# A change to a kernel

A Trainium2 kernel in raw Bass. Each change is traced through the code before it is run; then its result is given, and at the end why.

## The inputs

From the reference program:

~~~python
D_MODEL = 1024
BATCH = 1
SEQ = 512
DEPTH = 2
DEC_BATCH = 8
DEC_SEQ = 16
PAST_LEN = 256
CHUNK = 64
N_HEADS = 8
N_KV_HEADS = 2
HEAD_DIM = 64
GQA_GROUP = N_HEADS // N_KV_HEADS
ATT_WIDTH = N_HEADS * HEAD_DIM
KV_WIDTH = N_KV_HEADS * HEAD_DIM
IDX_HEADS = 8
IDX_DIM = 32
TOPK_MAX = 256
Q_BLOCK = 128
SGU_GROUPS = 4
SGU_CHUNK = 128
SGU_WIDTH = 512
SGU_GDIM = SGU_WIDTH // SGU_GROUPS
N_GROUPS = 4
EXP_PER_GROUP = 8
EXP_TOPK = 2
EXP_HIDDEN = 128
ROPE_THETA = 10000.0
EPS = 1e-6
IN_SPLITS = (ATT_WIDTH, KV_WIDTH, KV_WIDTH, IDX_HEADS * IDX_DIM, IDX_DIM, IDX_HEADS, SGU_WIDTH, SGU_WIDTH, D_MODEL, D_MODEL)
IN_OFFSETS = tuple(int(o) for o in np.cumsum(IN_SPLITS)[:-1])
IN_COLS = int(sum(IN_SPLITS))
kernel_name = 'hybrid_dsa_sgu_hmoe_stream_step'
_drawn_inputs = setup_inputs
def setup_inputs(seed: int = 0) -> dict:
    key = jax.random.key(seed)
    ks = jax.random.split(key, 23)
    def nrm(k, shape, scale):
        return scale * jax.random.normal(k, shape, jnp.float32)
    L, D = DEPTH, D_MODEL
    return {
        'x_prompt': nrm(ks[0], (BATCH, SEQ, D), 1.0),
        'x_sample': nrm(ks[1], (DEC_BATCH, DEC_SEQ, D), 1.0),
        'cache_k': nrm(ks[2], (L, DEC_BATCH, PAST_LEN, N_KV_HEADS, HEAD_DIM), 1.0),
        'cache_v': nrm(ks[3], (L, DEC_BATCH, PAST_LEN, N_KV_HEADS, HEAD_DIM), 1.0),
        'cache_kidx': nrm(ks[4], (L, DEC_BATCH, PAST_LEN, IDX_DIM), 1.0),
        'norm1': 1.0 + nrm(ks[5], (L, D), 0.02),
        'w_in': nrm(ks[6], (L, D, IN_COLS), D ** -0.5),
        'sgu_ln_g': 1.0 + nrm(ks[7], (L, SGU_WIDTH), 0.02),
        'sgu_ln_b': nrm(ks[8], (L, SGU_WIDTH), 0.02),
        'sgu_w': nrm(ks[9], (L, SGU_GROUPS, SGU_CHUNK, SGU_CHUNK), SGU_CHUNK ** -0.5),
        'sgu_b': 1.0 + nrm(ks[10], (L, SGU_GROUPS, SGU_CHUNK), 0.1),
        'w_pa': nrm(ks[11], (L, ATT_WIDTH, D), ATT_WIDTH ** -0.5),
        'w_pb': nrm(ks[12], (L, SGU_WIDTH, D), SGU_WIDTH ** -0.5),
        'w_out': nrm(ks[13], (L, D, D), D ** -0.5),
        'norm2': 1.0 + nrm(ks[14], (L, D), 0.02),
        'w_rg': nrm(ks[15], (L, D, N_GROUPS), D ** -0.5),
        'b_rg': nrm(ks[16], (L, N_GROUPS), 0.01),
        'w_re': nrm(ks[17], (L, D, N_GROUPS * EXP_PER_GROUP), D ** -0.5),
        'b_re': nrm(ks[18], (L, N_GROUPS * EXP_PER_GROUP), 0.01),
        'w_eg': nrm(ks[19], (L, N_GROUPS, EXP_PER_GROUP, D, EXP_HIDDEN), D ** -0.5),
        'w_eu': nrm(ks[20], (L, N_GROUPS, EXP_PER_GROUP, D, EXP_HIDDEN), D ** -0.5),
        'w_ed': nrm(ks[21], (L, N_GROUPS, EXP_PER_GROUP, EXP_HIDDEN, D), EXP_HIDDEN ** -0.5),
        'final_norm': 1.0 + nrm(ks[22], (D,), 0.02),
    }
def setup_inputs(seed=0):
    import zlib
    import numpy as np
    out = dict(_drawn_inputs(seed))
    spreads = {}
    factors = {'sgu_ln_b': 2.982, 'b_rg': 2.946, 'final_norm': 2.816}
    for name, (base, spread) in spreads.items():
        noise = np.random.default_rng([zlib.crc32(name.encode()), seed]).standard_normal(out[name].shape)
        drawn = base * np.exp(spread * noise) if base else spread * noise
        out[name] = jnp.asarray(drawn.astype(out[name].dtype))
    for name, factor in factors.items():
        out[name] = (out[name] * factor).astype(out[name].dtype)
    return out
~~~

## The kernel

This version passes the check below. Parts that the changes do not touch are left out, as marked.

~~~python
from contextlib import ExitStack
import numpy as np
import concourse.bass as bass
from concourse import mybir
F32, I32, U32 = mybir.dt.float32, mybir.dt.int32, mybir.dt.uint32
ALU = mybir.AluOpType
ACT = mybir.ActivationFunctionType
AX = mybir.AxisListType
P = 128
DEPTH, D = 2, 1024
SEQ, STREAMS, FRAMES, PAST = 512, 8, 16, 256
PT = SEQ // P
NT = PT + 1
ROWS = NT * P
KD = D // P
HEADS, KV, HD = 8, 2, 64
GQ = HEADS // KV
IH, ID = 8, 32
# ... lines 19 to 24 left out
K0, V0, QI0, KI0, WI0 = 512, 640, 768, 1024, 1056
QKV_W = 1064
# ... lines 27 to 29 left out
BLK = 512
TOPK_P, TOPK_S = 128, 68
KEYS = [P * (t + 1) for t in range(PT)] + [PAST + FRAMES]
MB_AT = [sum(KEYS[:t]) for t in range(NT)]
MB_W = sum(KEYS)
NEG = -3.3e38
# ... lines 36 to 46 left out
UNITS = EXPERTS + ALWAYS + 2 * REST
COLS_T = UNITS // 2
PLACES = 10
# ... lines 50 to 68 stand in the diff
EARLY = 1
PBUF = 4
SBANK = (0, 1, 6)
PROMPT_UNITS = [(t, j, g) for t in range(PT) for j in range(GQ) for g in range(KV)]
# ... lines 73 to 83 left out
def over(ap, n, axis, shape):
    return ap.unsqueeze(axis).broadcast_to(shape)
def build(nc, a, o):
    ctx = ExitStack()
    with ctx:
        def sb(name, shape):
            return ctx.enter_context(nc.sbuf_tensor(name, shape, F32))
# ... lines 91 to 94 left out
        xt = sb("xt", [P, KD, ROWS])
        qkv = sb("qkv", [P, NT, QKV_W])
        uv = sb("uv", [P, 2, NT, BLK])
# ... lines 98 to 102 left out
        scr = sb("scr", [P, 2048])
        ident = sb("ident", [P, P])
        tril = sb("tril", [P, P])
        rope_t = sb("rope_t", [P, NT, HD + ID])
        quad = sb("quad", [P, 2, P])
        pair = sb("pair", [P, 4, P])
        own = sb("own", [P, STREAMS])
        gain = sb("gain", [P, DEPTH, 2, KD])
# ... lines 111 to 117 stand in the diff
        more = sb("more", [P, 4096])
        counted = sb("counted", [P, (ALWAYS + 2 * REST) * (EXPERTS + 1)])
        ss, rs = stat[:, 0:5], stat[:, 5:10]
        mx, nmx, den, rden = (stat[:, 60 + PBUF * i:60 + PBUF * (i + 1)] for i in range(4))
        moments = stat[:, 18:28].rearrange("p (t c) -> p t c", c=2)
# ... lines 123 to 129 stand in the diff
        kis = att[:, :, :].rearrange("p a b -> p (a b)")[:, 1536:1536 + 2 * KEYS[PT]].rearrange(
            "p (s k) -> p s k", s=2)
        sgt_flat = sgt[:, :, :].rearrange("p a b -> p (a b)")
        qis = sgt_flat[:, 0:2048].rearrange("p (s h q) -> p s h q", s=2, h=IH)
        qt = sgt_flat[:, 0:2048].rearrange("p (j r) -> p j r", j=GQ)
        qts = sgt_flat[:, 0:2048].rearrange("p (s j q) -> p s j q", s=4, j=GQ)
        ki_rep = kt[:, :]
        qis_rep = mb[:, 0:1024].rearrange("p (h c d) -> p h c d", h=IH, c=4)
        kis_rep = mb[:, 1024:1152]
        ks_rep = [sgt_flat[:, 2048:2176], sgt_flat[:, 2176:2304]]
        def score(t):
            return mb[:, MB_AT[t]:MB_AT[t] + KEYS[t]]
# ... lines 142 to 167 left out
        wr = kt[:, 0:KD * 36].rearrange("p (k c) -> p k c", k=KD)
# ... lines 169 to 181 left out
        before = scr[:, 1728:1856]
# ... lines 183 to 206 left out
        xn2 = [uv[:, :, :, :].rearrange("p c t w -> p (c t w)")[:, D * t:D * (t + 1)] for t in range(NT)]
        xin = [xn2[q] for q in range(XBUF)]
        banks = [ctx.enter_context(nc.psum_tensor(f"bank{i}", [P, BLK], F32)) for i in range(8)]
# ... lines 210 to 223 left out
        x_over, y_over = sem("x_over"), sem("y_over")
        params, ln_loaded, wr_loaded = sem("params"), sem("ln_loaded"), sem("wr_loaded")
        kv_out, sguv_out = sem("kv_out"), sem("sguv_out")
# ... lines 227 to 233 stand in the diff
                 "sw_psum sw_done sg_psum sg_used sgt_psum sgt_done mg_gate mg_proj mg_sig mg_done "
# ... lines 235 to 241 stand in the diff
         sw_psum, sw_done, sg_psum, sg_used, sgt_psum, sgt_done, mg_gate, mg_proj, mg_sig, mg_done,
         mt_psum, mt_done, xo_psum, xo_done, r_psum, r_exp, r_sub, gu_psum, silu_done, h_done,
         xd_out, chosen_ready, count_psum, experts_known, onehot_ready, table_psum, table_ready,
# ... lines 245 to 268 left out
        def key_scores(eng, at):
            t = IDX_TILES[at]
            s = score(t)
            for h in range(IH):
                m = IH * at + h
                eng.wait_ge(idx_relu, m + 1)
                w = qkv[:, t, WI0 + h:WI0 + h + 1]
                r = relu_b[m % 2][:, 0:KEYS[t]]
                if h == 0:
                    ins = eng.tensor_scalar(s, r, w, None, ALU.mult)
                elif eng is nc.vector:
                    ins = eng.scalar_tensor_tensor(s, r, w, s, ALU.mult, ALU.add)
                else:
                    eng.tensor_scalar(r, r, w, None, ALU.mult).then_inc(weighted, 1)
                    eng.wait_ge(weighted, (IH - 1) * (at - 1) + h)
                    ins = eng.tensor_tensor(s, s, r, ALU.add)
                used, n = idx_use(m)
                ins.then_inc(used, 1)
                eng.wait_ge(used, n)
        @block.sync
        def _(sp):
            for l in range(DEPTH):
                sp.dma_start(gain[:, l, 0, :], a["norm1"][l].rearrange("(p k) -> p k", k=KD)).then_inc(s_gain, 16)
                sp.dma_start(gain[:, l, 1, :], a["norm2"][l].rearrange("(p k) -> p k", k=KD)).then_inc(s_gain, 16)
            for t in range(PT):
                sp.dma_start(x[:, t, :], a["x_prompt"][0, t * P:(t + 1) * P, :]).then_inc(s_x[t], 16)
            sp.dma_start(x[:, PT, :], a["x_sample"].rearrange("b t d -> (b t) d")).then_inc(s_x[PT], 16)
            with sp.Fori(0, DEPTH) as L:
                w_in = a["w_in"][L].rearrange("(p k) c -> p k c", k=KD)
                def load(u, dst, src):
                    sp.dma_start(dst, src).then_inc(slot[u % SLOTS], 16)
                def at(u):
                    return ring[:, u % SLOTS, :]
                def cols(u, c0, w=BLK):
                    load(u, at(u)[:, 0:KD * w].rearrange("p (k c) -> p k c", k=KD), w_in[:, :, c0:c0 + w])
# ... lines 304 to 311 left out
                for u in range(16):
                    if u >= SLOTS:
                        sp.wait_ge(unit_done, u - SLOTS + 1)
                    if u == PABU[0] + 1:
                        expert(0, EXPERTS * L)
                    if u == GAU[1] + 1:
                        sp.wait_ge(unit_done, VCU + 1)
                        sp.wait_ge(rows_sent, 1)
# ... lines 320 to 326 stand in the diff
                            load(u, at(u)[:, 512 + 256 * h:768 + 256 * h].rearrange("p (b d) -> p b d", b=STREAMS),
                                 a["cache_kidx"][L].rearrange("b (t p) d -> t p b d", p=P)[h])
                    elif u == UU:
# ... lines 330 to 363 left out
                for e, done in ((3, 13), (4, 14), (5, 14), (6, 15), (7, 15), (8, 16)):
                    sp.wait_ge(unit_done, done)
                    expert(e, EXPERTS * L + e)
                for t in range(NT):
                    sp.wait_ge(xn_ready, NT + t + 1)
                    sp.dma_start(xd[t * P:(t + 1) * P, :], xn2[t]).then_inc(xd_out, 16)
                sp.wait_ge(r_psum, 1)
# ... lines 371 to 380 left out
                with sp.If(sp.value_load(over_count[:, 0:1], min_val=0, max_val=OVER) != 0):
# ... lines 382 to 387 left out
                    sp.sem_inc(over_sent, 1)
# ... lines 389 to 394 left out
                for key in s_go:
                    sp.sem_inc(s_go[key], 1)
# ... lines 397 to 400 left out
            sp.dma_start(o[1].rearrange("b t d -> (b t) d"), x[:, PT, :]).then_inc(s_out, 16)
            sp.wait_ge(s_out, 16 * NT)
        @block.gpsimd
        def _(pool):
            def power(dst, src, scale, ready, n, out_sem, w=NT):
                pool.wait_ge(ready, n)
                pool.tensor_scalar(dst, src, scale, EPS, ALU.mult, ALU.add).then_inc(s_pool, 1)
                pool.wait_ge(s_pool, 1)
                pool.sem_clear(s_pool)
                pool.tensor_tensor(dst, dst, half[:, 0:w], ALU.pow).then_inc(out_sem, 1)
# ... lines 411 to 417 left out
            pool.dma_start(rope_t[:, :, :], a["rope"].rearrange("t p c -> p t c")).then_inc(s_rope, 16)
            pool.dma_start(yd[0:P, 0:HD + ID], a["rope"][0]).then_inc(y_over, 16)
# ... lines 420 to 440 left out
            pool.sem_inc(s_const, 1)
            pool.sem_clear(s_pool)
            with pool.Fori(0, DEPTH) as L:
# ... lines 444 to 446 left out
                for b in range(STREAMS):
                    q = slice(FRAMES * b, FRAMES * (b + 1))
# ... lines 449 to 454 stand in the diff
                            dst = o[2 + n][L][0, t * P:(t + 1) * P]
                            dst = dst if n == 2 else dst.rearrange("t g d -> t (g d)")
                        else:
# ... lines 458 to 471 stand in the diff
                pool.wait_ge(qk_psum, 1 + GQ)
                for g in range(KV):
                    c0 = K0 + HD * g
                    pool.tensor_copy(ks_rep[g].rearrange("p (c d) -> p c d", c=2),
                                     over(qkv[:, PT, c0:c0 + HD], 2, 1, [P, 2, HD])).then_inc(ks_rep_done, 1)
                for g in range(KV):
                    if g:
# ... lines 479 to 491 left out
                        pool.dma_start(o[8][L].rearrange("b t c -> (b t) c"), uv[:, 1, PT, :]).then_inc(sguv_out, 16)
                        pool.wait_ge(ks_psum, 7)
                    q = qkv[:, PT, 0:512].rearrange("p (j g d) -> p j g d", g=KV, j=GQ)[:, :, g, :]
                    pool.tensor_copy(qkv[:, 0:GQ, Q_REP:Q_REP + P].rearrange("p j (c d) -> p j c d", c=2),
                                     q.unsqueeze(2).broadcast_to([P, GQ, 2, HD])).then_inc(rep_done, 1)
                pool.wait_ge(kv_out, 48 * NT * L + 48 * NT)
                pool.wait_ge(sguv_out, 16 * L + 16)
                pool.sem_inc(rows_sent, 1)
                pool.wait_ge(s_psum, NAU)
# ... lines 501 to 508 stand in the diff
                def gather(b, q, landed_sem):
                    pool.tensor_copy(now[0][q], table[:, 0, bass.ds(b, 1)]).then_inc(s_pool, 1)
# ... lines 511 to 540 left out
        def _(pe):
            pe.wait_ge(s_ident, 1)
            idm = ident[:, :]
            def norm_transposes(phase, tiles):
                for t in tiles:
                    pe.wait_ge(xn_ready, NT * phase + t + 1)
                    for hf in range(2):
                        n = 2 * t + hf
                        if n >= 4:
                            pe.wait_ge(xt_done, 2 * NT * phase + n - 3)
                        for k in range(4):
                            mm = pe.transpose(banks[n % 4][:, k * P:(k + 1) * P],
                                              (xn2[t] if phase else xn[t % 2])[:, 4 * hf + k:D:KD], idm)
                        mm.then_inc(xt_psum, 1)
            with pe.Fori(0, DEPTH) as L:
# ... lines 556 to 559 left out
                def project(u, t, out, w=BLK):
                    rhs = unit(u)[:, 0:KD * w].rearrange("p (k c) -> p k c", k=KD)
                    for k in range(KD):
# ... lines 563 to 574 stand in the diff
                    w = QKV_W - KI0 if u == IU else BLK
                    mm = project(u, t, banks[4 + n % 4][:, 0:w], w)
                    mm.then_inc(proj_psum, 1)
# ... lines 578 to 584 stand in the diff
                for s in range(2):
                    for h in range(2):
                        mm = pe.transpose(banks[0][:, 256 * s + 128 * h:256 * s + 128 * h + 128],
# ... lines 588 to 596 stand in the diff
                                      ki_rep[:, t * P:(t + 1) * P], idm)
                mm.then_inc(kx_psum, 1)
                for j in range(2):
                    for t in range(PT):
                        mm = pe.transpose(banks[2 + j][:, t * P:(t + 1) * P],
                                          qkv[:, t, QI0 + P * j:QI0 + P * (j + 1)], idm)
# ... lines 603 to 608 stand in the diff
                        mm = pe.transpose(banks[1 + j][:, h * P:(h + 1) * P],
# ... lines 610 to 621 stand in the diff
                            mm = pe.matmul(out, qit[r, h // 4, t * P:(t + 1) * P], kit[r, 0:KEYS[t]],
                                           start=True, stop=True)
                        else:
# ... lines 625 to 641 stand in the diff
                        wait_unit(KCU)
                        pe.wait_ge(early_done, EARLY)
# ... lines 644 to 651 left out
                    else:
                        pe.wait_ge(ks_rep_done, g + 1)
                        mm = pe.transpose(banks[7][:, 0:P], ks_rep[g], idm)
                    mm.then_inc(ks_psum, 1)
                def stream_queries(g):
                    pe.wait_ge(ks_done, 6)
                    pe.wait_ge(rep_done, NT + 1 + g)
# ... lines 659 to 663 left out
                    if g:
                        pe.drain().then_inc(unit_done, 1)
# ... lines 666 to 692 left out
                def values(n):
# ... lines 694 to 705 left out
                    else:
                        if n == NPU + GQ - 1:
                            wait_unit(VCU)
# ... lines 709 to 720 left out
                def gate_step(t, k):
# ... lines 722 to 725 left out
                    if k < KD:
                        mm = pe.matmul(banks[7][:, :], xt[:, k, t * P:(t + 1) * P],
                                       unit(GAU[0])[:, k * BLK:(k + 1) * BLK], start=(k == 0), stop=(k == KD - 1))
                        if k == KD - 1:
                            mm.then_inc(early_psum, 1)
# ... lines 731 to 743 left out
                pe.drain().then_inc(unit_done, 1)
# ... lines 745 to 753 left out
                pe.drain().then_inc(unit_done, 1)
# ... lines 755 to 772 left out
                for n in range(2 * NT):
# ... lines 774 to 782 left out
                    if t == NT - 1:
                        mm.then_inc(unit_done, 1)
                    project(GBU[c], t, b[1][:, :]).then_inc(mg_gate, 1)
                    if t == NT - 1:
                        pe.drain().then_inc(unit_done, 1)
# ... lines 788 to 795 left out
                    if t == NT - 1:
                        pe.drain().then_inc(unit_done, 1)
                pe.wait_ge(mg_done, 2 * NT)
                for n in range(2 * NT):
                    t, hf = divmod(n, 2)
                    if n >= 4:
                        pe.wait_ge(mt_done, n - 3)
# ... lines 803 to 835 stand in the diff
                for m in range(2 * NT):
                    pe.wait_ge(onehot_ready, m + 1)
# ... lines 838 to 855 left out
                def hidden_across(z):
                    pe.transpose(banks[7][:, 0:P], hidden[z], idm).then_inc(ht_psum, 1)
# ... lines 858 to 917 left out
        def _(act):
            def squares(t, junk, done):
                act.activation(junk, x[:, t, :], ACT.Square, accum_out=ss[:, t:t + 1]).then_inc(done, 1)
            def rows(phase, t):
                if phase == 0 and t >= 2:
                    act.wait_ge(xt_psum, 2 * (t - 1))
                act.activation(xn2[t] if phase else xn[t % 2], x[:, t, :], ACT.Copy,
                               scale=rs[:, t:t + 1]).then_inc(xn_ready, 1)
            for t in range(NT):
                act.wait_ge(s_x[t], 16)
                squares(t, xt_flat[:, D * t:D * (t + 1)], s_squares)
            act.wait_ge(s_roots, 1)
            with act.Fori(0, DEPTH) as L:
# ... lines 931 to 954 stand in the diff
                    act.activation(dst, banks[1 + i][:, :], ACT.Copy).then_inc(kx_done, 1)
                act.wait_ge(kx_psum, 5)
                for c in range(4):
                    r = slice(ID * c, ID * c + ID)
# ... lines 959 to 964 stand in the diff
                        act.wait_ge(idx_psum, m + 1)
# ... lines 966 to 976 stand in the diff
                    if step < 2:
                        ins = act.activation(qkv[:, 2 * step:2 * step + 2, SK0[g]:SK0[g] + PAST],
                                             banks[7][:, :].rearrange("p (s k) -> p s k", s=2), ACT.Copy)
# ... lines 980 to 990 left out
                def probs_out(n):
                    t = ATT_UNITS[n][0]
                    act.wait_ge(pt_psum, n + 1)
                    if n >= PBUF:
                        act.wait_ge(pv_done, n - PBUF + 1 if n < NPU + GQ else NPU + 1)
                    w = KEYS[t] if t < PT else 3 * P
                    act.activation(probs_t[n % PBUF][:, 0:w], banks[2 + n % 2][:, 0:w], ACT.Copy).then_inc(pt_done, 1)
                def tile_out(t):
                    act.wait_ge(o_psum, t + 1)
                    act.activation(att[:, :, t * P:(t + 1) * P],
                                   banks[4 + t % 2][:, :].rearrange("p (j q) -> p j q", j=GQ), ACT.Copy).then_inc(o_done, 1)
                exps(0)
                for n in range(NAU):
                    if n in GATE_STEPS and GATE_STEPS[n][1] == KD:
                        t = GATE_STEPS[n][0]
                        act.wait_ge(early_psum, t + 1)
                        act.activation(early_gate[t], banks[7][:, :], ACT.Sigmoid).then_inc(early_done, 1)
# ... lines 1008 to 1017 left out
                for m in range(2):
                    act.wait_ge(sw_psum, m + 1)
                    act.activation(scr[:, 512 * m:512 * m + 512], banks[6 + m][:, :], ACT.Copy).then_inc(sw_done, 1)
                for t in range(NT):
                    act.wait_ge(sgt_psum, t + 1)
                    act.activation(sgt[:, :, t * P:(t + 1) * P],
                                   banks[4 + t % 4][:, :].rearrange("p (g q) -> p g q", g=SG), ACT.Copy).then_inc(sgt_done, 1)
# ... lines 1025 to 1031 left out
                    ins.then_inc(mg_sig, 1)
                for n in range(2 * NT):
                    t, hf = divmod(n, 2)
# ... lines 1035 to 1047 stand in the diff
                    act.activation(v, v, ACT.Exp).then_inc(r_exp, 1)
                act.wait_ge(table_ready, 1)
                def silu(b, z):
                    act.wait_ge(gu_psum, b + 1)
                    act.activation(hidden[z], banks[2 + z][:, 0:P], ACT.Silu).then_inc(silu_done, 1)
                def across_out(b, z):
                    act.wait_ge(ht_psum, b + 1)
                    act.activation(hidden_t[z], banks[7][:, 0:P], ACT.Copy).then_inc(ht_ready, 1)
# ... lines 1056 to 1076 left out
                for t in range(NT):
                    act.wait_ge(x_new, t + 1)
                    squares(t, xt_flat[:, D * t:D * (t + 1)], sq_done)
                next_layer(act, "act")
            for t in range(NT):
                act.activation(x[:, t, :], x[:, t, :], ACT.Copy, scale=rs[:, t:t + 1]).then_inc(s_fin_x, 1)
        @block.vector
        def _(dve):
            V = nc.vector
            count = [0]
            def then(ins):
                count[0] += 1
                ins.then_inc(dve_chain, 1)
                dve.wait_ge(dve_chain, count[0])
            def rows_transposed(phase, t, L):
                for hf in range(2):
                    n = 2 * t + hf
                    dve.wait_ge(xt_psum, 2 * NT * phase + n + 1)
                    V.tensor_tensor(xt[:, 4 * hf:4 * hf + 4, t * P:(t + 1) * P],
                                    banks[n % 4][:, :].rearrange("p (k q) -> p k q", k=4),
                                    gain[:, bass.ds(L, 1), phase, 4 * hf:4 * hf + 4].rearrange("p l k -> p (l k)").unsqueeze(2).broadcast_to([P, 4, P]),
                                    ALU.mult).then_inc(xt_done, 1)
            def rotate(t, c0, heads, d, table):
                h2 = d // 2
# ... lines 1101 to 1108 stand in the diff
                    ins = V.tensor_tensor(t2[:, :, z, :], src[:, :, 1 - z, :], over(sin, heads, 1, bc), ALU.mult)
                then(ins)
                V.tensor_tensor(src[:, :, 0, :], t1[:, :, 0, :], t2[:, :, 0, :], ALU.subtract)
                then(V.tensor_tensor(src[:, :, 1, :], t1[:, :, 1, :], t2[:, :, 1, :], ALU.add))
            def select(tiles):
                last = {t: count[0] for t in tiles}
                def step(t, make, *args, **kwargs):
                    dve.wait_ge(dve_chain, last[t])
                    make(*args, **kwargs).then_inc(dve_chain, 1)
                    count[0] += 1
                    last[t] = count[0]
                for r in range(TOPK_P // 8):
                    turn = [(t, score(t), bests[i], TOPK_P if t < PT else TOPK_S) for i, t in enumerate(tiles)]
                    turn = [u for u in turn if 8 * r < u[3]]
                    for t, s, best, k in turn:
                        step(t, V.max, best, s)
                    for t, s, best, k in turn:
                        if k - 8 * r < 8:
                            step(t, V.memset, best[:, k - 8 * r:8], SEL)
                    for t, s, best, k in turn:
                        step(t, V.match_replace, out=s, in_to_replace=best, in_values=s, imm_value=SEL)
                for t in tiles:
                    step(t, V.tensor_scalar, score(t), score(t), SEL, OFF, ALU.not_equal, ALU.mult)
                dve.wait_ge(dve_chain, count[0])
# ... lines 1133 to 1145 left out
            def dispatch(L):
# ... lines 1147 to 1151 left out
                V.nop().then_inc(chosen_ready, 1)
                dve.wait_ge(wr_loaded, 48 * L + 48)
# ... lines 1154 to 1175 left out
                src, dst, step = need, scan_a, 1
                while step < EXPERTS:
                    V.tensor_copy(dst[:, 0:step], src[:, 0:step])
                    then(V.tensor_tensor(dst[:, step:], src[:, step:], src[:, :EXPERTS - step], ALU.add))
                    src, dst, step = dst, (scan_b if dst is scan_a else scan_a), 2 * step
# ... lines 1181 to 1201 left out
                V.nop().then_inc(experts_known, 1)
# ... lines 1203 to 1209 left out
                V.nop().then_inc(table_ready, 1)
# ... lines 1211 to 1215 left out
            with dve.Fori(0, DEPTH) as L:
                count[0] = 0
                for t in range(NT):
                    rows_transposed(0, t, L)
# ... lines 1220 to 1232 stand in the diff
                        ins = V.tensor_tensor(qis[:, s, 4 * j:4 * j + 4, :],
                                              banks[1 + j][:, :].rearrange("p (h q) -> p h q", h=4),
                                              over(quad[:, s, :], 4, 1, [P, 4, P]), ALU.mult)
                    ins.then_inc(qis_done, 1)
                V.memset(score(0)[:, :], 0.0).then_inc(dve_chain, 1)
# ... lines 1238 to 1259 stand in the diff
                        then(V.bn_aggr(moments[:, t, :], bns))
                    if i == 2 * NT - 1:
                        V.nop().then_inc(ln_stat, 1)
                def masked_logits(n):
                    t = ATT_UNITS[n][0]
                    if n in QUERIES_AT:
                        g = QUERIES_AT[n]
                        dve.wait_ge(ks_psum, 7 + g)
                        for s in range(4):
                            V.tensor_tensor(qts[:, s, :, :], banks[7][:, :].rearrange("p (j q) -> p j q", j=GQ),
                                            over(pair[:, s, :], GQ, 1, [P, GQ, P]), ALU.mult).then_inc(qts_done, 1)
# ... lines 1271 to 1300 left out
                dve.wait_ge(slot[SU % SLOTS], landed(SU))
# ... lines 1302 to 1319 left out
                for n in range(2 * NT):
# ... lines 1321 to 1324 left out
                    t1 = scr[:, 1024 * (n % 2):1024 * (n % 2) + 512]
                    t2 = scr[:, 1024 * (n % 2) + 512:1024 * (n % 2) + 1024]
                    V.tensor_tensor(t1, early_gate[n] if n < EARLY else t1, b[2][:, :], ALU.mult)
                    then(V.tensor_tensor(t2, t2, b[3][:, :], ALU.mult))
                    if n == 2 * NT - 1:
# ... lines 1330 to 1345 stand in the diff
                    V.memset(r_, NEG)
                V.memset(ones, 1.0)
                then(V.tensor_scalar(before, tril[:, :], -1.0, 1.0, ALU.mult, ALU.add))
                dve.wait_ge(r_psum, 1)
# ... lines 1350 to 1371 left out
                V.tensor_tensor(e8, l8, m8e[:, :, 0:1].broadcast_to([P, NT, NE]), ALU.subtract).then_inc(r_sub, 1)
# ... lines 1373 to 1398 left out
                for t in range(NT):
# ... lines 1400 to 1405 left out
                    ins.then_inc(x_new, 1)
# ... lines 1407 to 1443 left out
~~~

## The check

Each version is built for the chip and then run in the instruction-level simulator with its race detector on. The run must end, and the outputs must be finite and agree with the reference within bounds. A version can fail by a data race, a semaphore race, a deadlock, NaN or inf, wrong values, a read of memory that it has not written, or a refusal by the build. The simulator fills memory that was never written with NaN and refuses most reads of bytes that still belong to an earlier tile.

## Change 1, to the kernel above

~~~diff
--- before.py
+++ after.py
@@ -50,19 +50,20 @@
 XBUF = 4
 MAGIC = 12582912.0
 BELOW = 0.4921875
-NORM2 = ((0, NT - 2), (NT - 2, NT - 1), (NT - 1, NT))
 YBUF = 2
 AT_TABLE = 1220
 AT_OVER = AT_TABLE + 2 * COLS_T
 AT_WIDE = AT_OVER + ALWAYS + 2 * REST + 1 + 2 * XBUF
 assert AT_WIDE + 3 * COLS_T <= sum(KEYS)
 NOWHERE = 1e6
-(QU, KU, IU, UU, VU, KCU, VCU, SU) = range(8)
+(KU, IU, QU, VU, UU, KCU, VCU, SU) = range(8)
 GAU, GBU, PABU = (8, 11), (9, 12), (10, 13)
 OUTU = (14, 15)
 IDX_TILES = (3, 1, 2, 4)
-HEAD_JOBS = range(3 * NT, 3 * NT + 2)
-TAIL_JOBS = {1: range(3 * NT + 2, 3 * NT + 5), 3: range(3 * NT + 5, 5 * NT)}
+PROJ_JOBS = [(u, t) for u in (KU, IU, QU, VU, UU) for t in range(NT)]
+IDX_AT = 2 * NT + 3
+IDX_PART = 4
+LAST_JOBS = IDX_AT + len(IDX_TILES) * (IH // IDX_PART)
 UNIT_DMAS = {u: 1 for u in range(16)} | {IU: 3, KCU: 4, VCU: 2, PABU[0]: 4, PABU[1]: 4}
 def landed(u):
     return 16 * sum(UNIT_DMAS[v] for v in range(u + 1) if v % SLOTS == u % SLOTS)
@@ -111,7 +112,7 @@
         rbias = sb("rbias", [P, NG + EXPERTS])
         sbias = sb("sbias", [P, 2, SG])
         corner = sb("corner", [P, SG, FRAMES])
-        stat = sb("stat", [P, 92])
+        stat = sb("stat", [P, 100])
         over_sum = stat[0:1, 57:58]
         over_past = stat[0:1, 58:59].bitcast(I32)
         over_new = stat[0:1, 59:60]
@@ -123,7 +124,7 @@
         lrs = stat[:, 28:33]
         half = stat[:, 33:38]
         bns = stat[:, 38:44]
-        bests = [stat[:, c:c + 8] for c in (44, 76, 84)]
+        bests = [stat[:, c:c + 8] for c in (44, 76, 84, 92)]
         var_e = stat[:, 52:57]
         qit = att[:, :, :].rearrange("p a b -> p (a b)")[:, 0:1024].rearrange("p (j r) -> p j r", j=2)
         kit = att[:, :, :].rearrange("p a b -> p (a b)")[:, 1024:1536]
@@ -227,7 +228,7 @@
         first = sem("arrived")
         arrived = first
         slot = [sem(f"slot{i}") for i in range(SLOTS)]
-        names = ("early_psum early_done idx_used_pool weighted ks_rep_done score_done unit_done rows_sent sq_done x_new rs_ready xn_ready "
+        names = ("early_psum early_done idx_used_pool weighted ks_rep_done score_done turned_idx unit_done rows_sent sq_done x_new rs_ready xn_ready "
                  "xt_psum xt_done proj_psum proj_free rope_done rep_done kx_psum kx_done qis_done idx_psum "
                  "idx_relu idx_used qk_psum qk_done s_psum p_raw p_exp p_ready pt_psum pt_done "
                  "pv_done o_psum o_done ks_psum ks_done qts_done ln_stat ln_rs ln_done swm_ready "
@@ -235,7 +236,7 @@
                  "mt_psum mt_done xo_psum xo_done r_psum r_exp r_sub gu_psum silu_done h_done "
                  "xd_out chosen_ready count_psum experts_known onehot_ready table_psum table_ready "
                  "xin_psum xin_ready ht_psum ht_ready turn over_free over_sent over_w y_ready y_psum dve_chain act_chain").split()
-        (early_psum, early_done, idx_used_pool, weighted, ks_rep_done, score_done, unit_done, rows_sent, sq_done, x_new, rs_ready, xn_ready,
+        (early_psum, early_done, idx_used_pool, weighted, ks_rep_done, score_done, turned_idx, unit_done, rows_sent, sq_done, x_new, rs_ready, xn_ready,
          xt_psum, xt_done, proj_psum, proj_free, rope_done, rep_done, kx_psum, kx_done, qis_done, idx_psum,
          idx_relu, idx_used, qk_psum, qk_done, s_psum, p_raw, p_exp, p_ready, pt_psum, pt_done,
          pv_done, o_psum, o_done, ks_psum, ks_done, qts_done, ln_stat, ln_rs, ln_done, swm_ready,
@@ -320,7 +321,7 @@
                         expert(1, EXPERTS * L + 1)
                         expert(2, EXPERTS * L + 2)
                     if u in (QU, KU):
-                        cols(u, u * BLK)
+                        cols(u, (QU, KU).index(u) * BLK)
                     elif u == IU:
                         cols(u, KI0, QKV_W - KI0)
                         for h in range(2):
@@ -449,6 +450,16 @@
                     pool.dma_start(sbias[q, 1, :], a["sgu_b"][L][:, 0:FRAMES].rearrange("g i -> i g")).then_inc(params, 16)
                     pool.dma_start(corner[q, :, :], a["sgu_w"][L][:, 0:FRAMES, 0:FRAMES].rearrange("g i j -> i g j")).then_inc(params, 16)
                 for t in range(NT):
+                    pool.wait_ge(turned_idx, t + 1)
+                    dst = ki_rep[:, t * P:(t + 1) * P] if t < PT else kis_rep
+                    if t == PT:
+                        pool.tensor_copy(qis_rep[:, :, :, :],
+                                         qkv[:, t, QI0:KI0].rearrange("p (h d) -> p h d", h=IH).unsqueeze(2).broadcast_to([P, IH, 4, ID]))
+                    pool.tensor_copy(dst.rearrange("p (c d) -> p c d", c=4),
+                                     over(qkv[:, t, KI0:KI0 + ID], 4, 1, [P, 4, ID])).then_inc(rep_done, 1)
+                key_scores(pool, 1)
+                pool.sem_inc(score_done, 1)
+                for t in range(NT):
                     pool.wait_ge(rope_done, t + 1)
                     for c0, w, n in ((K0, P, 0), (V0, P, 1), (KI0, ID, 2)):
                         if t < PT:
@@ -458,14 +469,6 @@
                             dst = o[5 + n][L]
                             dst = dst.rearrange("b t d -> (b t) d") if n == 2 else dst.rearrange("b t g d -> (b t) (g d)")
                         pool.dma_start(dst, qkv[:, t, c0:c0 + w]).then_inc(kv_out, 16)
-                    dst = ki_rep[:, t * P:(t + 1) * P] if t < PT else kis_rep
-                    if t == PT:
-                        pool.tensor_copy(qis_rep[:, :, :, :],
-                                         qkv[:, t, QI0:KI0].rearrange("p (h d) -> p h d", h=IH).unsqueeze(2).broadcast_to([P, IH, 4, ID]))
-                    pool.tensor_copy(dst.rearrange("p (c d) -> p c d", c=4),
-                                     over(qkv[:, t, KI0:KI0 + ID], 4, 1, [P, 4, ID])).then_inc(rep_done, 1)
-                key_scores(pool, 1)
-                pool.sem_inc(score_done, 1)
                 pool.wait_ge(unit_done, SU - SLOTS + 1)
                 pool.dma_start(ln_g, a["sgu_ln_g"][L].partition_broadcast(P)).then_inc(ln_loaded, 16)
                 pool.dma_start(ln_b, a["sgu_ln_b"][L].partition_broadcast(P)).then_inc(ln_loaded, 16)
@@ -501,8 +504,8 @@
                 pool.dma_start(wr[:, :, 0:NG], a["w_rg"][L].rearrange("(p k) c -> p k c", k=KD)).then_inc(wr_loaded, 16)
                 pool.dma_start(wr[:, :, NG:], a["w_re"][L].rearrange("(p k) c -> p k c", k=KD)).then_inc(wr_loaded, 16)
                 pool.dma_start(ids, a["ids"]).then_inc(wr_loaded, 16)
-                for t0, t1 in NORM2:
-                    power(rs[:, t0:t1], ss[:, t0:t1], 1.0 / D, sq_done, t1, rs_ready, t1 - t0)
+                for t in range(NT):
+                    power(rs[:, t:t + 1], ss[:, t:t + 1], 1.0 / D, sq_done, t + 1, rs_ready, 1)
                 pool.wait_ge(table_ready, 1)
                 pool.wait_ge(xd_out, 16 * NT)
                 pool.wait_ge(r_psum, 1)
@@ -563,12 +566,11 @@
                         mm = pe.matmul(out, xt[:, k, t * P:(t + 1) * P], rhs[:, k, :],
                                        start=(k == 0), stop=(k == KD - 1))
                     return mm
-                jobs = [(u, t) for u in (QU, KU, IU, UU, VU) for t in range(NT)]
                 def proj_job(n):
-                    u, t = jobs[n]
+                    u, t = PROJ_JOBS[n]
                     if t == 0:
                         wait_unit(u)
-                    if u == QU:
+                    if u == KU:
                         pe.wait_ge(xt_done, 2 * t + 2)
                     if n >= 4:
                         pe.wait_ge(proj_free, n - 3)
@@ -578,7 +580,7 @@
                     if t == NT - 1 and u != IU:
                         pe.drain().then_inc(unit_done, 1)
                 norm_transposes(0, range(NT))
-                for n in range(3 * NT):
+                for n in range(2 * NT):
                     proj_job(n)
                 pe.wait_ge(xt_done, 2 * NT)
                 kidx = unit(IU)[:, 512:1024].rearrange("p (h s c) -> p h s c", h=2, s=2)
@@ -588,9 +590,9 @@
                                           kidx[:, h, s, :], idm)
                 mm.then_inc(kx_psum, 1)
                 pe.drain().then_inc(unit_done, 1)
-                for n in HEAD_JOBS:
+                for n in range(2 * NT, IDX_AT - 1):
                     proj_job(n)
-                pe.wait_ge(rope_done, NT)
+                pe.wait_ge(turned_idx, NT)
                 pe.wait_ge(rep_done, NT)
                 for t in range(PT):
                     mm = pe.transpose(banks[1][:, t * P:(t + 1) * P],
@@ -603,6 +605,7 @@
                     mm.then_inc(kx_psum, 1)
                 pe.wait_ge(kx_done, 1)
                 pe.transpose(banks[0][:, 0:P], kis_rep, idm).then_inc(kx_psum, 1)
+                proj_job(IDX_AT - 1)
                 for j in range(2):
                     pe.wait_ge(kx_done, 2 + j)
                     for h in range(4):
@@ -610,12 +613,15 @@
                                           qis_rep[:, 4 * j + h, :, :].rearrange("p c d -> p (c d)"), idm)
                     mm.then_inc(kx_psum, 1)
                 pe.wait_ge(kx_done, 5)
-                pe.wait_ge(qis_done, 2)
                 for at, t in enumerate(IDX_TILES):
+                    if t == PT:
+                        pe.wait_ge(qis_done, 2)
                     for h in range(IH):
                         m = IH * at + h
                         if m >= 4:
                             pe.wait_ge(idx_relu, m - 3)
+                        elif m in (1, 2):
+                            pe.wait_ge(qis_done, m)
                         out = banks[m % 4][:, 0:KEYS[t]]
                         if t < PT:
                             r = slice(ID * (h % 4), ID * (h % 4) + ID)
@@ -625,17 +631,23 @@
                             for s in range(2):
                                 mm = pe.matmul(out, qis[:, s, h, :], kis[:, s, :], start=(s == 0), stop=(s == 1))
                         mm.then_inc(idx_psum, 1)
-                    for n in TAIL_JOBS.get(at, ()):
-                        proj_job(n)
+                        if h % IDX_PART == IDX_PART - 1:
+                            proj_job(IDX_AT + m // IDX_PART)
                 pe.wait_ge(idx_relu, IH * len(IDX_TILES))
+                pe.wait_ge(rope_done, NT)
                 for t in range(PT):
                     mm = pe.transpose(banks[0][:, t * P:(t + 1) * P], qkv[:, t, K0:K0 + P], idm)
                 mm.then_inc(qk_psum, 1)
+                for j in range(GQ):
+                    if j == GQ - 1:
+                        proj_job(LAST_JOBS)
+                        pe.wait_ge(qk_done, 1)
+                    for t in range(PT):
+                        mm = pe.transpose(banks[(1 + j) % 4][:, t * P:(t + 1) * P], qkv[:, t, j * P:(j + 1) * P], idm)
+                    mm.then_inc(qk_psum, 1)
+                for n in range(LAST_JOBS + 1, 5 * NT):
+                    proj_job(n)
                 pe.wait_ge(proj_free, 5 * NT)
-                for j in range(GQ):
-                    for t in range(PT):
-                        mm = pe.transpose(banks[4 + j][:, t * P:(t + 1) * P], qkv[:, t, j * P:(j + 1) * P], idm)
-                    mm.then_inc(qk_psum, 1)
                 pe.wait_ge(qk_done, 1 + GQ)
                 def stream_keys(g, step):
                     if g == 0 and step == 0:
@@ -803,33 +815,33 @@
                     for k in range(4):
                         mm = pe.transpose(banks[n % 4][:, k * P:(k + 1) * P], uv[:, hf, t, k * P:(k + 1) * P], idm)
                     mm.then_inc(mt_psum, 1)
+                def route(t):
+                    pe.wait_ge(xt_done, 2 * NT + 2 * t + 2)
+                    for k in range(KD):
+                        mm = pe.matmul(banks[4][:, 36 * t:36 * t + 36], xt[:, k, t * P:(t + 1) * P], wr[:, k, :],
+                                       start=(k == 0), stop=(k == KD - 1))
+                    return mm
                 for n in range(2 * NT):
-                    c, t = divmod(n, NT)
+                    t, c = divmod(n, 2)
                     if t == 0:
                         wait_unit(OUTU[c])
                     if c == 0:
                         pe.wait_ge(mt_done, 2 * t + 2)
-                    if n >= 4:
-                        pe.wait_ge(xo_done, n - 3)
-                    project(OUTU[c], t, banks[4 + n % 4][:, :]).then_inc(xo_psum, 1)
+                    if n >= 3:
+                        pe.wait_ge(xo_done, n - 2)
+                    mm = project(OUTU[c], t, banks[5 + n % 3][:, :])
+                    mm.then_inc(xo_psum, 1)
                     if t == NT - 1:
                         pe.drain().then_inc(unit_done, 1)
-                    if n == 2 * NT - 2:
-                        norm_transposes(1, range(*NORM2[0]))
-                def route(tiles):
-                    for t in tiles:
-                        pe.wait_ge(xt_done, 2 * NT + 2 * t + 2)
-                        for k in range(KD):
-                            mm = pe.matmul(banks[4][:, 36 * t:36 * t + 36], xt[:, k, t * P:(t + 1) * P], wr[:, k, :],
-                                           start=(k == 0), stop=(k == KD - 1))
-                    return mm
-                pe.wait_ge(xo_done, 2 * NT - 1)
-                pe.wait_ge(wr_loaded, 48 * L + 48)
-                route(range(*NORM2[0]))
-                norm_transposes(1, range(*NORM2[1]))
-                route(range(*NORM2[1]))
-                norm_transposes(1, range(*NORM2[2]))
-                route(range(*NORM2[2])).then_inc(r_psum, 1)
+                    if t >= 2 and c == 0:
+                        if t == 2:
+                            pe.wait_ge(wr_loaded, 48 * L + 48)
+                        route(t - 2)
+                    if t >= 1 and c == 1:
+                        norm_transposes(1, (t - 1,))
+                route(NT - 2)
+                norm_transposes(1, (NT - 1,))
+                route(NT - 1).then_inc(r_psum, 1)
                 pe.wait_ge(chosen_ready, 1)
                 pe.matmul(banks[5][:, 0:NT * EXPERTS], before, scr[:, P:P + NT * EXPERTS], start=True, stop=True)
                 pe.matmul(banks[6][:, 0:NT * EXPERTS], ones, scr[:, P:P + NT * EXPERTS], start=True, stop=True).then_inc(count_psum, 1)
@@ -931,24 +943,24 @@
                 for t in range(NT):
                     rows(0, t)
                 def proj_out(n):
-                    u, t = divmod(n, NT)
+                    u, t = PROJ_JOBS[n]
                     act.wait_ge(proj_psum, n + 1)
                     b = banks[4 + n % 4]
-                    if u == 0:
+                    if u == QU:
                         ins = act.activation(qkv[:, t, 0:BLK].rearrange("p (j g d) -> p g j d", g=KV, j=GQ),
                                              b[:, :].rearrange("p (g j d) -> p g j d", g=KV, j=GQ), ACT.Copy)
-                    elif u == 1:
-                        ins = act.activation(qkv[:, t, BLK * u:BLK * u + BLK], b[:, :], ACT.Copy)
-                    elif u == 2:
+                    elif u == KU:
+                        ins = act.activation(qkv[:, t, K0:K0 + BLK], b[:, :], ACT.Copy)
+                    elif u == IU:
                         ins = act.activation(qkv[:, t, KI0:QKV_W], b[:, 0:QKV_W - KI0], ACT.Copy)
                     else:
-                        ins = act.activation(uv[:, u - 3, t, :], b[:, :], ACT.Gelu_apprx_tanh)
+                        ins = act.activation(uv[:, (UU, VU).index(u), t, :], b[:, :], ACT.Gelu_apprx_tanh)
                     ins.then_inc(proj_free, 1)
-                for n in range(3 * NT):
+                for n in range(2 * NT):
                     proj_out(n)
                 act.wait_ge(kx_psum, 1)
                 act.activation(kis[:, :, 0:PAST], banks[0][:, :].rearrange("p (s k) -> p s k", s=2), ACT.Copy).then_inc(kx_done, 1)
-                for n in HEAD_JOBS:
+                for n in range(2 * NT, IDX_AT - 1):
                     proj_out(n)
                 for i, dst in enumerate((kit, qit[:, 0, :], qit[:, 1, :])):
                     act.wait_ge(kx_psum, i + 2)
@@ -959,6 +971,7 @@
                     src = banks[0][r, 0:P].rearrange("p (s q) -> p s q", s=2)[:, :, FRAMES * c:FRAMES * c + FRAMES]
                     ins = act.activation(kis[r, :, PAST:PAST + FRAMES], src, ACT.Copy)
                 ins.then_inc(kx_done, 1)
+                proj_out(IDX_AT - 1)
                 for at, t in enumerate(IDX_TILES):
                     for h in range(IH):
                         m = IH * at + h
@@ -966,11 +979,15 @@
                         if m >= 2:
                             act.wait_ge(*idx_use(m - 2))
                         act.activation(relu_b[m % 2][:, 0:KEYS[t]], banks[m % 4][:, 0:KEYS[t]], ACT.Relu).then_inc(idx_relu, 1)
-                    for n in TAIL_JOBS.get(at, ()):
-                        proj_out(n)
+                        if h % IDX_PART == IDX_PART - 1:
+                            proj_out(IDX_AT + m // IDX_PART)
                 for i, dst in enumerate([kt[:, :]] + [qt[:, j, :] for j in range(GQ)]):
+                    if i == GQ:
+                        proj_out(LAST_JOBS)
                     act.wait_ge(qk_psum, i + 1)
-                    act.activation(dst, banks[0 if i == 0 else 3 + i][:, :], ACT.Copy).then_inc(qk_done, 1)
+                    act.activation(dst, banks[i % 4][:, :], ACT.Copy).then_inc(qk_done, 1)
+                for n in range(LAST_JOBS + 1, 5 * NT):
+                    proj_out(n)
                 def stream_keys(g, step):
                     act.wait_ge(ks_psum, 3 * g + step + 1)
                     act.wait_ge(kv_out, 48 * NT * L + 48 * NT)
@@ -1035,13 +1052,11 @@
                     act.wait_ge(mt_psum, n + 1)
                     act.activation(xt[:, 4 * hf:4 * hf + 4, t * P:(t + 1) * P],
                                    banks[n % 4][:, :].rearrange("p (k q) -> p k q", k=4), ACT.Copy).then_inc(mt_done, 1)
-                for i, (t0, t1) in enumerate(NORM2):
-                    for t in range(t0, t1):
-                        act.wait_ge(xo_done, NT + t + 1)
-                        squares(t, xn2[t], sq_done)
-                    act.wait_ge(rs_ready, i + 1)
-                    for t in range(t0, t1):
-                        rows(1, t)
+                for t in range(NT):
+                    act.wait_ge(xo_done, 2 * t + 2)
+                    squares(t, xn2[t], sq_done)
+                    act.wait_ge(rs_ready, t + 1)
+                    rows(1, t)
                 for m in range(2):
                     act.wait_ge(r_sub, m + 1)
                     v = (eg, e8)[m]
@@ -1101,8 +1116,8 @@
                 src = qkv[:, t, c0:c0 + heads * d].rearrange("p (h a i) -> p h a i", a=2, i=h2)
                 cos, sin = table[:, 0:h2], table[:, h2:d]
                 w = heads * d
-                t1 = scr[:, 0:w].rearrange("p (h a i) -> p h a i", a=2, i=h2)
-                t2 = scr[:, 1024:1024 + w].rearrange("p (h a i) -> p h a i", a=2, i=h2)
+                t1 = more[:, 0:w].rearrange("p (h a i) -> p h a i", a=2, i=h2)
+                t2 = more[:, 1024:1024 + w].rearrange("p (h a i) -> p h a i", a=2, i=h2)
                 bc = [P, heads, h2]
                 for z in range(2):
                     V.tensor_tensor(t1[:, :, z, :], src[:, :, z, :], over(cos, heads, 1, bc), ALU.mult)
@@ -1220,13 +1235,10 @@
                 dve.wait_ge(s_rope, 16)
                 dve.wait_ge(s_const, 1)
                 for t in range(NT):
-                    dve.wait_ge(proj_free, 2 * NT + t + 1)
-                    dve.wait_ge(xt_psum, 2 * NT)
-                    k_all = HEADS + KV
-                    rotate(t, 0, k_all, HD, rope_t[:, t, 0:HD])
+                    dve.wait_ge(proj_free, NT + t + 1)
                     rotate(t, QI0, IH + 1, ID, rope_t[:, t, HD:HD + ID])
                     V.tensor_scalar(qkv[:, t, WI0:QKV_W], qkv[:, t, WI0:QKV_W], IH ** -0.5, None,
-                                    ALU.mult).then_inc(rope_done, 1)
+                                    ALU.mult).then_inc(turned_idx, 1)
                 for j in range(2):
                     dve.wait_ge(kx_psum, 6 + j)
                     for s in range(2):
@@ -1238,22 +1250,25 @@
                 count[0] += 1
                 dve.wait_ge(dve_chain, count[0])
                 then(V.memset(score(0)[0:64, 64:P], OFF))
-                dve.wait_ge(rope_done, NT)
+                dve.wait_ge(turned_idx, NT)
                 key_scores(nc.vector, 0)
-                then(V.memset(score(IDX_TILES[0])[0:64, KEYS[IDX_TILES[0]] - 64:], NEG))
-                select(IDX_TILES[:1])
+                for t in range(NT):
+                    dve.wait_ge(proj_free, 2 * NT + t + 1)
+                    k_all = HEADS + KV
+                    rotate(t, 0, k_all, HD, rope_t[:, t, 0:HD])
+                    V.nop().then_inc(rope_done, 1)
                 key_scores(nc.vector, 2)
                 key_scores(nc.vector, 3)
                 dve.wait_ge(score_done, 1)
-                for t in IDX_TILES[1:]:
+                for t in IDX_TILES:
                     if t < PT:
                         ins = V.memset(score(t)[0:64, KEYS[t] - 64:], NEG)
                 then(ins)
-                select(IDX_TILES[1:])
+                select(IDX_TILES)
                 def ln_step(i):
                     t, what = divmod(i, 2)
                     if i == 0:
-                        dve.wait_ge(proj_free, 5 * NT)
+                        dve.wait_ge(proj_free, 4 * NT)
                     if what == 0:
                         then(V.bn_stats(bns, uv[:, 1, t, :]))
                     else:
@@ -1330,16 +1345,15 @@
                         dve.wait_ge(rows_sent, 1)
                     V.tensor_tensor(uv[:, c, t, :], t1, t2, ALU.add).then_inc(mg_done, 1)
                 def residual(n):
-                    c, t = divmod(n, NT)
+                    t, c = divmod(n, 2)
                     dve.wait_ge(xo_psum, n + 1)
                     xs = x[:, t, BLK * c:BLK * c + BLK]
-                    V.tensor_tensor(xs, xs, banks[4 + n % 4][:, :], ALU.add).then_inc(xo_done, 1)
-                for n in range(2 * NT - 1):
-                    residual(n)
-                for t in range(NT - 2):
-                    rows_transposed(1, t, L)
-                residual(2 * NT - 1)
-                rows_transposed(1, NT - 2, L)
+                    V.tensor_tensor(xs, xs, banks[5 + n % 3][:, :], ALU.add).then_inc(xo_done, 1)
+                for t in range(NT):
+                    residual(2 * t)
+                    residual(2 * t + 1)
+                    if t:
+                        rows_transposed(1, t - 1, L)
                 rows_transposed(1, NT - 1, L)
                 for w_, r_ in ((w16, r8), (w16e, r8e)):
                     V.memset(w_, NEG)
~~~

### Trace

1. The diff in order:
 - Constants: `NORM2` goes. Units are renumbered KU=0, IU=1, QU=2, VU=3, UU=4. `PROJ_JOBS` arrives, with `IDX_AT` = 13 and `LAST_JOBS` = 13+4·2 = 21.
 - `stat` grows 92 to 100 columns, and a fourth `bests` sits at 92.
 - A semaphore `turned_idx` is added in both lists.
 - SP: `cols` column index for QU and KU.
 - Pool: replicas and `key_scores(pool, 1)` move ahead of the row DMAs. `power` runs per tile.
 - PE: projection order, jobs inside the index loop, q transposes in banks 1,2,3,0, output projections in banks 5..7 tile-major, and `route` and norm transposes interleaved.
 - ACT: matching order, and norm per tile.
 - DVE: `rotate` scratch moves from `scr` to `more`. Index rotation comes first and q/k rotation after `key_scores(0)`. There is one `select` of four tiles, `ln_step` waits 4·NT, and residuals are tile-major.

2. Are columns and destinations consistent? `(QU, KU).index(u) * BLK` gives QU 0 and KU 512. ACT writes QU to 0:512, KU to `K0:K0 + BLK` = 512:1024, IU to 1024:1064. `(UU, VU).index(u)` gives UU 0 and VU 1, the planes read as u and v. `UNIT_DMAS` and `landed` are keyed by name. Consistent.

3. Does `unit_done` count in unit order? KU drains after job 4 (1), IU after the `kidx` transposes (2), QU after job 14 (3), VU after 19 (4), UU after 24 (5). `wait_unit` falls at jobs 0, 5, 10, 15, 20. IU needs no second drain because of `u != IU`. In order.

4. Is every job issued once, in the same order on PE and ACT? PE: 0..9, 10..11, 12, then `IDX_AT + m // IDX_PART` for m=3,7,...,31 gives 13..20, then 21, then 22..24. ACT prints the same sequence. Job n waits `proj_free` n-3: job 12 waits 9, job 13 waits 10, job 21 waits 18, each already produced by earlier ACT trips.

5. Could the kx stage interlock? PE does job 11, waits `turned_idx` 5 and `rep_done` 5, makes `kx_psum` 2..4, then 5 after `kx_done` 1, then job 12. ACT copies 2..5, then `proj_out(12)`. PE's j=0 transposes into bank 1 wait `kx_done` 2 (kit read), j=1 into bank 2 waits 3. `turned_idx` needs `proj_free` NT+t+1, at most 10, which ACT produces earlier. Pool needs only `turned_idx`. No cycle.

6. The blanket `qis_done` 2 wait is gone. m=0 uses bank 0, guarded by `kx_done` 5. m=1 uses bank 1 and waits `qis_done` 1. m=2 uses bank 2 and waits 2. m=3 uses bank 3, whose last copy is `kx_done` 4. From m=4, `idx_relu` m-3 guards. Tile 4 reads `qis` after `qis_done` 2. Closed by `elif m in (1, 2)`.

7. Does DVE's late q/k rotation starve the relus? It needs `proj_free` 11..15, and 15 is job 14, which ACT does after relu m=7. Relus 0..7 need only uses by `key_scores(nc.vector, 0)`, which DVE runs first. Relus 8..15 are consumed by Pool, whose loop now precedes its `rope_done` waits. m=16 and later are consumed by DVE after rotation, which needs nothing past m=7. No deadlock.

8. Do Pool and DVE score writes hit live replicas? `qis_rep` is mb 0:1024 and `kis_rep` 1024:1152. Score 1 is 128:384, score 3 is 768:1280. The `score(0)` memset follows `kx_psum` 7, and scores wait `idx_relu`, which follows those transposes. Ordered.

9. Rotation data: the index rotate covers 768:1056, produced by jobs t and NT+t. The q/k rotate covers 0:640, produced by QU and KU. Weights at `WI0` are scaled before `turned_idx`, and both scorers wait for it. The new `V.nop().then_inc(rope_done, 1)` is sequencer-only, and the Trainium skill (PSUM page) warns that such an increment is no completion signal. Here `rotate` ends in `then(...)`, which waits `dve_chain` of the last add, and VectorE's queue is strict FIFO, so the subtract before it has finished too. Closed.

10. Scratch in `more`: widths 640 and 1024+640 = 1664 fit 4096. The second rotation now runs beside ACT's relus. The definition of `relu_b` is left out, as are other views of `more`, so disjointness cannot be shown from the lines. The removed `xt_psum` wait is covered by `rows_transposed(0, t, L)`, which waits up to 2·NT on DVE itself.

11. q transposes: bank 0 gets K (`qk_psum` 1), banks 1,2,3 get j=0..2, and j=3 waits `qk_done` 1 before bank 0. ACT reads `banks[i % 4]`: 0,1,2,3,0, with `proj_out(21)` before i=4, matching PE. `idx_relu` 32 frees all four. `qt` overwrites `qis` only after `qk_psum` 2, behind the index matmuls. Attention still waits `proj_free` 25 and `qk_done` 5.

12. Pool row DMAs wait `rope_done` t+1, implying K, V and KI are final. `kv_out` still totals 15 DMAs. `ln_step` waits 20: jobs 15..19 are VU, and it reads `uv[:, 1, t, :]`, so that suffices.

13. `select(IDX_TILES)`: four tiles index `bests` 0..3; 92+8 = 100 fits `stat`. Tile 3 now receives its NEG corner in the common loop. Pool's tile 1 is covered by `score_done`. The three memsets are followed by `then(ins)` on the last, in FIFO.

14. Output projections: banks 5+n%3, job n waits `xo_done` n-2, so residual n-3 has read that bank: n=3 waits 1, n=9 waits 7. DVE `divmod(n, 2)` agrees. `mg_done` 2·NT precedes the first write. Bank 4 belongs to `route` alone, disjoint columns of 36 up to 180, each group closed before the next; `first_mm` clears bits only, not data.

15. Interleave: after n=3 PE transposes tile 0, needing `xn_ready` 6, `rs_ready` 1, `sq_done` 1, `xo_done` 2. DVE has done residuals 0..3 and then reads `xt_psum`. n=4 then `route(0)` waits `xt_done` 12, from that DVE step. Middle: n=6, `route(1)` waits 14; n=7, tile 2 transposes wait `xt_done` 11 and 12. Last: n=8 `route(2)`, n=9 tile 3, `route(3)` waits 18, tile 4, `route(4)` waits 20. Every producer precedes it.

16. Can norm data overwrite something live? DVE writes `xt` tile t-1 after PE's projections of tile t, queued before the transposes. Banks 0..3 were last read by ACT's `mt` copies, before `rows(1, 0)` in ACT's FIFO. `squares(t, xn2[t])` overwrites `uv` after all `mt_psum`. OUTU[0] drains at n=8 and OUTU[1] at n=9, so counts 15 and 16 still name the right slots.

17. `power` per tile: add to `s_pool`, wait, clear, pow to `rs_ready`, five times; `half[:, 0:1]` fits. These calls now raise `rs_ready` to 5 instead of 3. Any later absolute wait on it would be in left-out lines; the printed ones use t+1. `wr_loaded` is issued before the powers, so the wait at t=2 is met.

18. All printed orders close. The riskiest new access is the q/k rotation writing `more` during the relus, closed only for its own size; `relu_b` is unseen, though moving off `scr` fits that new overlap. The tightest printed one, bank 0 reused for the fourth q transpose, is closed by `pe.wait_ge(qk_done, 1)`. The forecast is a pass.

Verdict before the run: it passes the check (chance of passing: 82 in 100).

### Result

The version passed the check.

## Why change 1 passed

A near version failed with a data race:

~~~text
RaceCondition: Single-core race (core 0)
READ(xt) without proper synchronization with prior op WRITE(xt) which is DVE instruction #7, but this READ is only synchronized with DVE instructions through #6.
Prior Instruction I-4359 : DVE TensorTensor wait:S[xt_psum]>=7 out=[dt.float32@xt_set+384:[[5120, 128], [640, 4], [1, 128]]] in=[dt.float32@bank2_set:[[512, 128], [1, 512]], dt.float32@gain_set:R[DVE_tmp_4340][[32, 128], [1, 4], [0, 128]]] op=AluOpType.mult  update:S[xt_done]++1
[cut]
~~~

From that version to this one:

~~~diff
--- before.py
+++ after.py
@@ -571,5 +571,5 @@
                     if t == 0:
                         wait_unit(u)
-                    if u == QU:
+                    if u == KU:
                         pe.wait_ge(xt_done, 2 * t + 2)
                     if n >= 4:
~~~

The projection order now starts with `KU`: `PROJ_JOBS` lists KU, IU, QU, VU, UU. The wait that lets PE read `xt` must therefore sit with `KU`. The line `if u == KU:` with `pe.wait_ge(xt_done, 2 * t + 2)` makes jobs 0 to 4 wait for 2, 4, 6, 8 and 10. Later units then read `xt` behind those waits in PE's own stream.

The near version kept `if u == QU:`, which first applies at job 10. Ahead of jobs 0 to 9, PE has only the waits in `norm_transposes(0, range(NT))`, `xt_done` n-3 for n=4 to 9, so at most 6; the printed `pe.wait_ge(xt_done, 2 * NT)` comes only after job 9. Six increments cover tiles 0 to 2. The message says the same: synchronized "only through #6", while DVE instruction #7 waits `xt_psum` >= 7 and writes `xt` at offset 384, the first half of tile 3. The reader is likely the matmuls of job 3, which need 8; the message does not name it. Job 4 needs 10 and lacked it too.

Before the change `QU` was the first unit, so the same `if u == QU:` protected every tile. The rule comes from the code and the message: the first reader of each `xt` tile must wait for both of its DVE writes.

On a chip. No chip run of this version is shown, and a pass in the simulator leaves that open.

The trace in hindsight. The forecast was right. The pass rests on steps 3 to 7 and 11 to 16, whose counts recompute. None of them tests `if u == KU:` with its `xt_done` wait. Step 4 checks only the `proj_free` waits of the same job and step 10 only DVE's `xt_psum`, so the hazard shown by the near run was left unexamined.

Step 10 rested on left-out lines for `relu_b` and the other views of `more`, and step 17 on left-out lines for later `rs_ready` waits. The pass settles both doubts for the simulator.

To carry over. When a change reorders jobs and one job kind carries the wait for a shared input, check that the wait moved to the kind that now runs first. Recount what the remaining waits cover for the last tiles, here `xt_done` 6 against the 8 and 10 needed.
